# A change to a kernel

A Trainium2 kernel in raw Bass. Each change is traced through the code before it is run; then its result is given, and at the end why.

## The inputs

From the reference program:

~~~python
D_MODEL = 1024
BATCH = 1
SEQ = 1024
DEPTH = 1
HEAD_DIM = 64
N_HEADS = D_MODEL // HEAD_DIM
N_HEADS_SB = N_HEADS // 2
N_HEADS_DIL = N_HEADS - N_HEADS_SB
D_SB = N_HEADS_SB * HEAD_DIM
D_DIL = N_HEADS_DIL * HEAD_DIM
D_IN = 3 * D_SB + 3 * D_DIL
D_FF = 2816
DILATED_PATTERNS = ((128, 1), (512, 4), (2048, 16))
BLOCK = 128
ROPE_THETA = 10000.0
RMS_EPS = 1e-6
HALF_STEP = 0.5
kernel_name = 'hybrid_stickbreak_dilated_macaron'
_drawn_inputs = setup_inputs
def setup_inputs(seed: int = 0) -> dict:
    key = jax.random.key(seed)
    ks = jax.random.split(key, 16)
    def normal(k, shape, scale):
        return jax.random.normal(k, shape, jnp.float32) * scale
    def gain(k, shape):
        return 1.0 + 0.02 * jax.random.normal(k, shape, jnp.float32)
    dm, df = D_MODEL ** -0.5, D_FF ** -0.5
    return {
        'x': normal(ks[0], (BATCH, SEQ, D_MODEL), 1.0),
        'ffn1_norm': gain(ks[1], (DEPTH, D_MODEL)),
        'ffn1_w_gate': normal(ks[2], (DEPTH, D_MODEL, D_FF), dm),
        'ffn1_w_up': normal(ks[3], (DEPTH, D_MODEL, D_FF), dm),
        'ffn1_w_down': normal(ks[4], (DEPTH, D_FF, D_MODEL), df),
        'mix_norm': gain(ks[5], (DEPTH, D_MODEL)),
        'w_in': normal(ks[6], (DEPTH, D_MODEL, D_IN), dm),
        'sb_out_norm': gain(ks[7], (DEPTH, D_SB)),
        'dil_out_norm': gain(ks[8], (DEPTH, D_DIL)),
        'w_out': normal(ks[9], (DEPTH, D_MODEL, D_MODEL), dm),
        'ffn2_norm': gain(ks[10], (DEPTH, D_MODEL)),
        'ffn2_w_gate': normal(ks[11], (DEPTH, D_MODEL, D_FF), dm),
        'ffn2_w_up': normal(ks[12], (DEPTH, D_MODEL, D_FF), dm),
        'ffn2_w_down': normal(ks[13], (DEPTH, D_FF, D_MODEL), df),
        'final_norm': gain(ks[14], (D_MODEL,)),
    }
def setup_inputs(seed=0):
    import zlib
    import numpy as np
    out = dict(_drawn_inputs(seed))
    spreads = {}
    factors = {'ffn1_norm': 5.052,
     'sb_out_norm': 5.703,
     'dil_out_norm': 5.956,
     'ffn2_norm': 8.0,
     'final_norm': 2.873}
    for name, (base, spread) in spreads.items():
        noise = np.random.default_rng([zlib.crc32(name.encode()), seed]).standard_normal(out[name].shape)
        drawn = base * np.exp(spread * noise) if base else spread * noise
        out[name] = jnp.asarray(drawn.astype(out[name].dtype))
    for name, factor in factors.items():
        out[name] = (out[name] * factor).astype(out[name].dtype)
    return out
~~~

## The kernel

This version passes the check below. Parts that the changes do not touch are left out, as marked.

~~~python
from contextlib import ExitStack
import numpy as np
import concourse.bass as bass
from concourse import mybir
F32 = mybir.dt.float32
F32R = mybir.dt.float32r
ALU = mybir.AluOpType
ACT = mybir.ActivationFunctionType
P = 128
SEQ = 1024
D = 1024
DFF = 2816
HEAD = 64
HALF = 512
TT = SEQ // P
KT = D // P
CH = 2
NCH = DFF // (CH * P)
PAIRS = 4
GROUP = D // 2
EPS = 1e-6
SCALE = HEAD ** -0.5
NEG = -1e30
# ... lines 24 to 33 left out
    for half in range(2):
# ... lines 35 to 50 left out
    for half in range(2):
# ... lines 52 to 65 left out
    for half in range(2):
# ... lines 67 to 75 left out
def address(eng, value):
    return value if isinstance(value, int) else eng.snap(value)
def ffn_block(nc, b, sem, tag, w_gate, w_up, w_down, x_dram, x_loaded_from, x_store, final):
    with ExitStack() as ctx:
        def sb(name, shape, dt=F32):
            return ctx.enter_context(nc.sbuf_tensor(f"{tag}_{name}", shape, dt))
# ... lines 82 to 117 left out
        BANK_Y = 4
# ... lines 119 to 319 left out
STEPS = 8
QG = 256
SB_KIND, DIL_KIND = 0, 1
HALVES = 6
V, Q, K = 0, 1, 2
PRODUCTS = ((V, 0), (V, 1), (Q, 0), (K, 0), (Q, 1), (K, 1))
UNITS = ((2, 2), (1, 2, 1), (2, 2, 2, 2), (1, 2, 2, 2, 1), (4, 4), (1, 2, 1), (1, 1, 1, 1), (1, 1, 1, 2, 3))
ENDS = {1: 0, 2: 1, 3: 2, 4: 3, 6: 4, 7: 5}
V_TURN = {2: 0, 3: 1}
TURNS = 22
def turn_index(s, j, v_turn):
    n = sum(u % 4 + 1 for u in range(s)) + j
    if v_turn:
        n += sum(1 for u in V_TURN if u < s) + (s in V_TURN)
    return n
def units_between(s, j):
    start = sum(map(sum, UNITS[:s])) + sum(UNITS[s][:j])
    return start, start + UNITS[s][j]
def mixer_norm_block(nc, b, sem):
    with ExitStack() as ctx:
        b.scaled = ctx.enter_context(nc.sbuf_tensor("mix_scaled", [P, 4, D], F32))
# ... lines 341 to 343 left out
        def _(act):
            norm_scalar(act, norm, b, None)
        @block.vector
        def _(dve):
            norm_vector(dve, norm, b)
        @block.tensor
        def _(pe):
            norm_tensor(pe, norm, b)
def heads_block(nc, b, sem, w_in, ident, neg_mask, log_count, cos, sin, o_dram):
    with ExitStack() as ctx:
        def sb(name, shape, dt=F32):
            return ctx.enter_context(nc.sbuf_tensor(f"heads_{name}", shape, dt))
# ... lines 356 to 358 left out
        qk_hi = [[sb(f"{n}_hi{kind}", [P, SEQ], F32R) for n in "qk"] for kind in range(2)]
        qk_lo = [[sb(f"{n}_lo{kind}", [P, SEQ], F32R) for n in "qk"] for kind in range(2)]
# ... lines 361 to 370 left out
        rot_in, rot_swap, rot_out = sb("rot_in", [P, HALF]), sb("rot_swap", [P, HALF]), sb("rot_out", [P, HALF])
# ... lines 372 to 378 left out
        proj_ready, proj_free = sem("proj_ready"), sem("proj_free")
        sb_hi_done = sem("sb_qk_hi_done")
        rot_swapped, rot_cos, rot_sin, rot_sum = (sem(f"rot_{n}") for n in ("swapped", "cos", "sin", "sum"))
        rot_hi_done, rot_split = sem("rot_hi_done"), sem("rot_split")
# ... lines 383 to 387 left out
        turned, turn_hi_done, turn_split = sem("turned"), sem("turn_hi_done"), sem("turn_split")
# ... lines 389 to 391 left out
        BANK_PV, BANK_TURN, BANK_PROJ = 4, 5, 7
        z = [b.ps[:, 2 * a:2 * a + 2, :].rearrange("p a c -> p (a c)") for a in range(2)]
        def pair_of(it, kind, ahead):
            k = kind + ahead
            return it + k // 2, k % 2
        def run(it, kind):
            return 2 * it + kind
        @block.sync
        def _(sp):
            def load_weights(it, kind, piece):
                n = 3 * kind + piece
                slot = n % 2
                first = address(sp, (6 * it + n) * P)
                sp.wait_ge(w_split, 2 + 6 * it + n - 1)
                sp.dma_start(w_raw[slot][:, :, :], w_in[bass.ds(first, P), :].rearrange(
                    "p (k c) -> p k c", k=KT)).then_inc(w_loaded[slot], 16)
            def store_head(it, kind, head):
                rows = slice(head * HEAD, (head + 1) * HEAD)
                first = address(sp, kind * GROUP + it * P + head * HEAD)
                sp.wait_ge(o_copied, 1 + STEPS * run(it, kind) + 4 * head + 4)
                sp.dma_start(o_dram[bass.ds(first, HEAD), :], o_stage[rows, :]
                             ).then_inc(o_stored[head], 16)
            def one_run(it, kind, project=True, more=True):
                it1, kind1 = pair_of(it, kind, 1)
                it2, kind2 = pair_of(it, kind, 2)
                if project:
                    load_weights(it1, kind1, K)
                if more:
                    load_weights(it2, kind2, V)
                store_head(it, kind, 0)
                if more:
                    load_weights(it2, kind2, Q)
                store_head(it, kind, 1)
            sp.sem_inc(w_split, 2)
            for dst, src in ((neg_f, neg_mask), (log_count_sb, log_count), (cos_sb, cos), (sin_sb, sin)):
                sp.dma_start(dst[:, :], src[:, :]).then_inc(tables_loaded, 16)
            load_weights(0, 0, V)
            load_weights(0, 0, Q)
            load_weights(0, 0, K)
            load_weights(0, 1, V)
            load_weights(0, 1, Q)
            sp.sem_inc(o_stored[0], 16)
            sp.sem_inc(o_stored[1], 16)
            with sp.Fori(0, PAIRS - 1) as it:
                one_run(it, SB_KIND)
# ... lines 437 to 442 left out
        def _(pool):
            def products(it, s):
                for a in range(2):
                    nk = P * (2 * (s % 4) + a + 1)
                    beta = weight[s % 2][a][:, SEQ - nk:SEQ]
                    pool.wait_ge(products_ready, 2 * STEPS * it + 2 * s + a + 1)
                    pool.tensor_tensor(beta, beta, stay[s % 2][a][:, SEQ - nk + 1:SEQ + 1], ALU.mult
                                       ).then_inc(sb_weights, 1)
            def rotate_cos(it, j):
                half = PRODUCTS[j][1]
                n = 4 * it + j - 2
                pool.wait_ge(proj_free, 1 + HALVES * run(it, DIL_KIND) + j + 1)
                pool.wait_ge(rot_split, 1 + n)
                pool.tensor_tensor(rot_out[:, :], rot_in[:, :], cos_sb[:, half * HALF:(half + 1) * HALF],
                                   ALU.mult).then_inc(rot_cos, 1)
            def step(it, kind, s, project=True, last=False):
                it1, kind1 = pair_of(it, kind, 1)
                if s < STEPS - 1:
                    if kind == SB_KIND:
                        products(it, s + 1)
                elif not last and kind1 == SB_KIND:
                    products(it1, 0)
                if project and kind1 == DIL_KIND and ENDS.get(s, 0) >= 2:
                    rotate_cos(it1, ENDS[s])
            def one_run(it, kind, project=True, last=False):
                for s in range(STEPS):
                    step(it, kind, s, project, last)
# ... lines 470 to 477 left out
        def _(act):
            def split_weights(it, kind, piece):
                n = 3 * kind + piece
                slot = n % 2
                act.wait_ge(w_loaded[slot], 16 * (3 * it + n // 2 + 1))
                done = {Q: 0, K: 2, V: -1}[piece]
                if not (piece == V and isinstance(it, int) and run(it, kind) == 0):
                    act.wait_ge(proj_ready, 1 + HALVES * run(it, kind) + done)
                act.activation(w_hi[slot][:, :, :], w_raw[slot][:, :, :], ACT.Copy).then_inc(w_hi_done, 1)
            def gates(it, s, a):
                nk = P * (2 * (s % 4) + a + 1)
                keys = slice(SEQ - nk, SEQ)
                act.wait_ge(z_ready, 1 + 2 * STEPS * run(it, SB_KIND) + 2 * s + a + 1)
                if not (isinstance(it, int) and it == 0 and s == 0):
                    act.wait_ge(turned, stage_free(it, SB_KIND, s))
                act.activation(weight[s % 2][a][:, keys], z[a][:, 0:nk], ACT.Sigmoid, scale=SCALE)
                act.activation(stay[s % 2][a][:, keys], z[a][:, 0:nk], ACT.Sigmoid, scale=-SCALE
                               ).then_inc(gates_ready, 1)
            def exponentials(it, s, a):
                nk = P * (2 * (s % 4) + a + 1)
                keys = slice(SEQ - nk, SEQ)
                c = 2 * (s % 2) + a
                act.wait_ge(dil_negmax, 2 * STEPS * it + 2 * s + a + 1)
                act.activation(weight[s % 2][a][:, keys], weight[s % 2][a][:, keys], ACT.Exp, scale=SCALE,
                               bias=neg_max[:, c:c + 1], accum_out=row_sum[:, c:c + 1]).then_inc(dil_exp, 1)
            def elementwise(it, kind, s, a):
                if kind == SB_KIND:
                    gates(it, s, a)
                else:
                    exponentials(it, s, a)
            def weights_hi(it, kind, s, j, v_turn):
                n = 2 + TURNS * run(it, kind) + turn_index(s, j, v_turn)
                bank = BANK_TURN + turn_index(s, j, v_turn) % 2
                if j == 0:
                    act.wait_ge(pv_ready, 1 + STEPS * run(it, kind) + s)
                act.wait_ge(turned, n + 1)
                for dst, cols in turn_parts(wt_hi, s, j):
                    last = act.activation(dst, b.ps[:, bank, cols], ACT.Copy)
                last.then_inc(turn_hi_done, 1)
            def v_hi_part(it, kind, half, n, bank):
                act.wait_ge(turned, n + 1)
                act.activation(v_both[kind][:, 4 * half:4 * half + 4, :, 0:HEAD],
                               b.ps[:, bank, :].rearrange("p (t h c) -> p t h c", h=2, c=HEAD), ACT.Copy
                               ).then_inc(turn_hi_done, 1)
            def projected(it, kind, j):
                piece, half = PRODUCTS[j]
                cols = slice(half * HALF, (half + 1) * HALF)
                act.wait_ge(proj_ready, 1 + HALVES * run(it, kind) + j + 1)
                if piece == V:
                    act.activation(v_turned[:, :], b.ps[:, BANK_PROJ, :], ACT.Copy).then_inc(proj_free, 1)
                elif kind == SB_KIND:
                    act.activation(qk_hi[kind][piece - 1][:, cols], b.ps[:, BANK_PROJ, :], ACT.Copy
                                   ).then_inc(sb_hi_done, 1)
                else:
                    act.wait_ge(rot_split, 1 + 4 * it + j - 2)
                    act.activation(rot_in[:, :], b.ps[:, BANK_PROJ, :], ACT.Copy).then_inc(proj_free, 1)
                    act.wait_ge(proj_free, 1 + HALVES * run(it, kind) + j + 1)
                    for head in range(2):
                        for part in range(2):
                            src = head * HEAD + part * 32
                            dst = head * HEAD + (1 - part) * 32
                            act.dma_start(rot_swap[dst:dst + 32, :], rot_in[src:src + 32, :]
                                          ).then_inc(rot_swapped, 16)
            def rotated_hi(it, j):
                piece, half = PRODUCTS[j]
                act.wait_ge(rot_sum, 4 * it + j - 2 + 1)
                act.activation(qk_hi[DIL_KIND][piece - 1][:, half * HALF:(half + 1) * HALF], rot_out[:, :],
                               ACT.Copy).then_inc(rot_hi_done, 1)
            def values_low(it, kind, s):
                act.wait_ge(pv_ready, 1 + STEPS * run(it, kind) + s + 1)
                act.activation(o_low[:, :], b.ps[HEAD:P, BANK_PV, 0:QG], ACT.Copy).then_inc(o_low_done, 1)
            def step(it, kind, s, project=True, last=False):
                it1, kind1 = pair_of(it, kind, 1)
                it2, kind2 = pair_of(it, kind, 2)
                nit, nkind, ns = (it, kind, s + 1) if s < STEPS - 1 else (it1, kind1, 0)
                ahead = not (last and s == STEPS - 1)
                if ahead:
                    elementwise(nit, nkind, ns, 0)
                if s > 0:
                    values_low(it, kind, s - 1)
                if project and s == 3:
                    split_weights(it1, kind1, K)
                if project and s in V_TURN:
                    i = turn_index(s, -1, True)
                    v_hi_part(it1, kind1, V_TURN[s], 2 + TURNS * run(it, kind) + i, BANK_TURN + i % 2)
                for j in range(s % 4 + 1):
                    weights_hi(it, kind, s, j, project)
                    if j == 0 and ahead:
                        elementwise(nit, nkind, ns, 1)
                    if j == 1 and s == 7 and more_after(it, project):
                        split_weights(it2, kind2, V)
                if s == 0 and kind == DIL_KIND:
                    rotated_hi(it, 5)
                if project and kind1 == DIL_KIND and s > 0 and ENDS.get(s - 1, 0) >= 2:
                    rotated_hi(it1, ENDS[s - 1])
                if project and s == 0:
                    split_weights(it1, kind1, Q)
                if project and s in ENDS:
                    projected(it1, kind1, ENDS[s])
                if s == STEPS - 1:
                    values_low(it, kind, s)
            def one_run(it, kind, project=True, last=False):
                for s in range(STEPS):
                    step(it, kind, s, project, last)
            split_weights(0, 0, V)
            split_weights(0, 0, Q)
            for j in range(HALVES):
                projected(0, 0, j)
                if j < 2:
                    v_hi_part(0, 0, j, j, BANK_TURN + j)
                if j == 1:
                    split_weights(0, 0, K)
                if j == 4:
                    split_weights(0, 1, V)
            elementwise(0, SB_KIND, 0, 0)
            elementwise(0, SB_KIND, 0, 1)
            with act.Fori(0, PAIRS - 1) as it:
# ... lines 595 to 599 left out
        def _(dve):
            def split_weights(it, kind, piece):
                n = 3 * kind + piece
                slot = n % 2
                dve.wait_ge(w_hi_done, 6 * it + n + 1)
                dve.tensor_tensor(w_lo[slot][:, :, :], w_raw[slot][:, :, :], w_hi[slot][:, :, :].bitcast(F32),
                                  ALU.subtract).then_inc(w_split, 1)
# ... lines 607 to 611 left out
            def masked_max(it, s, a):
                i = 2 * (s % 4) + a
                nk = P * (i + 1)
                keys = slice(SEQ - nk, SEQ)
                c = 2 * (s % 2) + a
                dve.wait_ge(z_ready, 1 + 2 * STEPS * run(it, DIL_KIND) + 2 * s + a + 1)
                dve.wait_ge(turned, stage_free(it, DIL_KIND, s))
                dve.wait_ge(tables_loaded, 16 * 4)
                dve.sem_inc(scores_seen, 1)
                dve.tensor_tensor_reduce(weight[s % 2][a][:, keys], z[a][:, 0:nk], log_count_sb[:, keys], 1.0,
                                         -3e38, ALU.add, ALU.max, row_max[:, c:c + 1]).then_inc(dil_max, 1)
                dve.wait_ge(dil_max, 2 * STEPS * it + 2 * s + a + 1)
                dve.tensor_scalar(neg_max[:, c:c + 1], row_max[:, c:c + 1], -SCALE, None, ALU.mult
                                  ).then_inc(dil_negmax, 1)
            def normalize(it, s, a):
                nk = P * (2 * (s % 4) + a + 1)
                keys = slice(SEQ - nk, SEQ)
                c = 2 * (s % 2) + a
                n = 2 * STEPS * it + 2 * s + a + 1
                dve.wait_ge(dil_exp, n)
                dve.reciprocal(row_inv[:, c:c + 1], row_sum[:, c:c + 1]).then_inc(dil_inv, 1)
                dve.wait_ge(dil_inv, n)
                dve.tensor_scalar(weight[s % 2][a][:, keys], weight[s % 2][a][:, keys], row_inv[:, c:c + 1], None,
                                  ALU.mult).then_inc(dil_weights, 1)
            def elementwise(it, kind, s, a):
                if kind == SB_KIND:
                    scan(it, s, a)
                else:
                    masked_max(it, s, a)
            def weights_lo(it, kind, s, j, v_turn):
                n = 2 + TURNS * run(it, kind) + turn_index(s, j, v_turn)
                bank = BANK_TURN + turn_index(s, j, v_turn) % 2
                dve.wait_ge(turn_hi_done, n + 1)
                for (dst, cols), (hi, _) in zip(turn_parts(wt_lo, s, j), turn_parts(wt_hi, s, j)):
                    last = dve.tensor_tensor(dst, b.ps[:, bank, cols], hi.bitcast(F32), ALU.subtract)
                last.then_inc(turn_split, 1)
            def v_lo_part(it, kind, half, n, bank):
                dve.wait_ge(turn_hi_done, n + 1)
                part = slice(4 * half, 4 * half + 4)
                dve.tensor_tensor(v_both[kind][:, part, :, HEAD:P],
                                  b.ps[:, bank, :].rearrange("p (t h c) -> p t h c", h=2, c=HEAD),
                                  v_both[kind][:, part, :, 0:HEAD].bitcast(F32), ALU.subtract
                                  ).then_inc(turn_split, 1)
            def values_out(it, kind, s):
                head, g = s // 4, s % 4
                rows = slice(head * HEAD, (head + 1) * HEAD)
                if g == 0:
                    dve.wait_ge(o_stored[head], 16 * (run(it, kind) + 1))
                dve.wait_ge(o_low_done, STEPS * run(it, kind) + s + 1)
                dve.tensor_tensor(o_stage[rows, g * QG:(g + 1) * QG], b.ps[0:HEAD, BANK_PV, 0:QG], o_low[:, :],
                                  ALU.add).then_inc(o_copied, 1)
            def projected_lo(it, j):
                piece, half = PRODUCTS[j]
                cols = slice(half * HALF, (half + 1) * HALF)
                dve.wait_ge(sb_hi_done, 4 * it + j - 2 + 1)
                dve.tensor_tensor(qk_lo[SB_KIND][piece - 1][:, cols], b.ps[:, BANK_PROJ, :],
                                  qk_hi[SB_KIND][piece - 1][:, cols].bitcast(F32), ALU.subtract
                                  ).then_inc(proj_free, 1)
            def rotate(it, j):
                half = PRODUCTS[j][1]
                cols = slice(half * HALF, (half + 1) * HALF)
                n = 4 * it + j - 2
                dve.wait_ge(rot_swapped, 64 * (n + 1))
                dve.tensor_tensor(rot_swap[:, :], rot_swap[:, :], sin_sb[:, cols], ALU.mult).then_inc(rot_sin, 1)
                dve.wait_ge(rot_sin, n + 1)
                dve.wait_ge(rot_cos, n + 1)
                dve.tensor_tensor(rot_out[:, :], rot_out[:, :], rot_swap[:, :], ALU.add).then_inc(rot_sum, 1)
            def rotated_lo(it, j):
                piece, half = PRODUCTS[j]
                cols = slice(half * HALF, (half + 1) * HALF)
                dve.wait_ge(rot_hi_done, 4 * it + j - 2 + 1)
                dve.tensor_tensor(qk_lo[DIL_KIND][piece - 1][:, cols], rot_out[:, :],
                                  qk_hi[DIL_KIND][piece - 1][:, cols].bitcast(F32), ALU.subtract
                                  ).then_inc(rot_split, 1)
            def step(it, kind, s, project=True, last=False):
                it1, kind1 = pair_of(it, kind, 1)
                it2, kind2 = pair_of(it, kind, 2)
                nit, nkind, ns = (it, kind, s + 1) if s < STEPS - 1 else (it1, kind1, 0)
                ahead = not (last and s == STEPS - 1)
                rot = None
                if s == 0 and kind == DIL_KIND:
                    rot = (it, 5)
                if project and kind1 == DIL_KIND and s > 0 and ENDS.get(s - 1, 0) >= 2:
                    rot = (it1, ENDS[s - 1])
                if ahead:
                    elementwise(nit, nkind, ns, 0)
                if s > 0:
                    values_out(it, kind, s - 1)
                if project and s == 3:
                    split_weights(it1, kind1, K)
                if project and s in V_TURN:
                    i = turn_index(s, -1, True)
                    v_lo_part(it1, kind1, V_TURN[s], 2 + TURNS * run(it, kind) + i, BANK_TURN + i % 2)
                for j in range(s % 4 + 1):
                    weights_lo(it, kind, s, j, project)
                    if j == 0 and ahead:
                        elementwise(nit, nkind, ns, 1)
                    if j == 1 and s == 7 and more_after(it, project):
                        split_weights(it2, kind2, V)
                if ahead and nkind == DIL_KIND:
                    normalize(nit, ns, 0)
                if rot:
                    rotate(*rot)
                if ahead and nkind == DIL_KIND:
                    normalize(nit, ns, 1)
                if rot:
                    rotated_lo(*rot)
                if project and s == 0:
                    split_weights(it1, kind1, Q)
                if project and kind1 == SB_KIND and ENDS.get(s, 0) >= 2:
                    projected_lo(it1, ENDS[s])
                if s == STEPS - 1:
                    values_out(it, kind, s)
            def one_run(it, kind, project=True, last=False):
                for s in range(STEPS):
                    step(it, kind, s, project, last)
# ... lines 728 to 731 left out
                for a in range(2):
                    ones = dve.memset(stay[s][a][:, SEQ:SEQ + 1], 1.0)
            ones.then_inc(tables_ready, 1)
            split_weights(0, 0, V)
            split_weights(0, 0, Q)
            for j in range(HALVES):
                if j < 2:
                    v_lo_part(0, 0, j, j, BANK_TURN + j)
                else:
                    projected_lo(0, j)
                if j == 1:
                    split_weights(0, 0, K)
                if j == 4:
                    split_weights(0, 1, V)
            elementwise(0, SB_KIND, 0, 0)
            elementwise(0, SB_KIND, 0, 1)
            with dve.Fori(0, PAIRS - 1) as it:
# ... lines 749 to 753 left out
        def _(pe):
            def project(it, kind, u0, u1):
                for u in range(u0, u1):
                    j, k = u // KT, u % KT
                    piece, half = PRODUCTS[j]
                    n = 3 * kind + piece
                    hi, lo = w_hi[n % 2], w_lo[n % 2]
                    cols = slice(half * HALF, (half + 1) * HALF)
                    out = b.ps[:, BANK_PROJ, :]
                    if k == 0:
                        pe.wait_ge(w_split, 2 + 6 * it + n + 1)
                        pe.wait_ge(proj_free, 1 + HALVES * run(it, kind) + j)
                    pe.matmul(out, hi[:, k, :], b.xn_hi[:, k, cols], start=(k == 0), stop=False)
                    pe.matmul(out, hi[:, k, :], b.xn_lo[:, k, cols], start=False, stop=False)
                    last = pe.matmul(out, lo[:, k, :], b.xn_hi[:, k, cols], start=False, stop=(k == KT - 1))
                    if k == KT - 1:
                        last.then_inc(proj_ready, 1)
            def scores(it, kind, s):
                head, g = s // 4, s % 4
                rows = slice(head * HEAD, (head + 1) * HEAD)
                (q_hi, k_hi), (q_lo, k_lo) = qk_hi[kind], qk_lo[kind]
                if s in (0, 2):
                    if kind == SB_KIND:
                        pe.wait_ge(proj_free, 1 + HALVES * run(it, kind) + (4 if s == 0 else 6))
                    else:
                        pe.wait_ge(rot_split, 1 + 4 * it + (2 if s == 0 else 4))
                for a in range(2):
                    i = 2 * g + a
                    nk = P * (i + 1)
                    if s > 0 or kind == DIL_KIND:
                        before = (it, kind, s - 1) if s > 0 else (it, SB_KIND, STEPS - 1)
                        if before[1] == SB_KIND:
                            pe.wait_ge(gates_ready, 2 * STEPS * before[0] + 2 * before[2] + a + 1)
                        else:
                            pe.wait_ge(dil_max, 2 * STEPS * before[0] + 2 * before[2] + a + 1)
                    elif not (isinstance(it, int) and it == 0):
                        pe.wait_ge(dil_max, 2 * STEPS * it - 2 + a + 1)
                    qt = slice(i * P, (i + 1) * P)
                    for c0 in range(0, nk, HALF):
                        c1 = min(nk, c0 + HALF)
                        out = z[a][:, c0:c1]
                        pe.matmul(out, q_hi[rows, qt], k_hi[rows, c0:c1], start=True, stop=False)
                        if kind == SB_KIND and c1 == nk:
                            pe.matmul(z[a][:, nk - P:nk], ident_r[:, :], neg_r[:, :], start=False, stop=False)
                        pe.matmul(out, q_hi[rows, qt], k_lo[rows, c0:c1], start=False, stop=False)
                        last = pe.matmul(out, q_lo[rows, qt], k_hi[rows, c0:c1], start=False, stop=True)
                    last.then_inc(z_ready, 1)
            def turn_weights(it, kind, s, j, v_turn):
# ... lines 802 to 805 left out
                        pe.wait_ge(sb_weights, 2 * STEPS * it + 2 * s + 2)
                    else:
                        pe.wait_ge(dil_weights, 2 * STEPS * it + 2 * s + 2)
                pe.wait_ge(turn_split, 2 + TURNS * run(it, kind) + n - 1)
                for kk in range(2):
                    for a in range(2):
                        key, i = 2 * j + kk, 2 * g + a
# ... lines 813 to 817 left out
                                            weight[s % 2][a][:, col:col + P], b.ident[:, :])
                last.then_inc(turned, 1)
            def turn_v(it, kind, half, bank, before):
                pe.wait_ge(proj_free, 1 + HALVES * run(it, kind) + half + 1)
                if before is not None:
                    pe.wait_ge(turn_split, before)
                for t in range(4):
                    last = pe.transpose(b.ps[:, bank, t * P:(t + 1) * P], v_turned[:, t * P:(t + 1) * P],
                                        b.ident[:, :])
                last.then_inc(turned, 1)
            def weighted_values(it, kind, s, j, v_turn):
                head, g = s // 4, s % 4
                pe.wait_ge(turn_split, 2 + TURNS * run(it, kind) + turn_index(s, j, v_turn) + 1)
                if j == 0:
                    pe.wait_ge(o_copied, 1 + STEPS * run(it, kind) + s)
                for k in (2 * j, 2 * j + 1):
                    end = k == 2 * g + 1
                    cols = slice(P, QG) if end else slice(0, QG)
                    out, v = b.ps[:, BANK_PV, cols], v_both[kind][:, k, head, :]
                    pe.matmul(out, v, wt_hi[:, k, cols], start=(k == 0), stop=False)
                    last = pe.matmul(out, v, wt_lo[:, k, cols], start=False, stop=end)
                if end:
                    last.then_inc(pv_ready, 1)
            def step(it, kind, s, proj=True, last=False):
                it1, kind1 = pair_of(it, kind, 1)
                nit, nkind, ns = (it, kind, s + 1) if s < STEPS - 1 else (it1, kind1, 0)
                if not (last and s == STEPS - 1):
                    scores(nit, nkind, ns)
                if s > 0:
                    weighted_values(it, kind, s - 1, (s - 1) % 4, proj)
                if proj and s in V_TURN:
                    i = turn_index(s, -1, True)
                    turn_v(it1, kind1, V_TURN[s], BANK_TURN + i % 2, 2 + TURNS * run(it, kind) + i - 1)
                for j in range(s % 4 + 1):
                    if proj:
                        project(it1, kind1, *units_between(s, j))
                    turn_weights(it, kind, s, j, proj)
                    if j > 0:
                        weighted_values(it, kind, s, j - 1, proj)
                if proj:
                    project(it1, kind1, *units_between(s, s % 4 + 1))
                if s == STEPS - 1:
                    weighted_values(it, kind, s, s % 4, proj)
            def one_run(it, kind, proj=True, last=False):
                for s in range(STEPS):
                    step(it, kind, s, proj, last)
# ... lines 864 to 869 left out
            pe.wait_ge(tables_ready, 1)
            for j in range(HALVES):
                project(0, 0, KT * j, KT * (j + 1))
                if j < 2:
                    turn_v(0, 0, j, BANK_TURN + j, None)
            scores(0, SB_KIND, 0)
            with pe.Fori(0, PAIRS - 1) as it:
                one_run(it, SB_KIND)
# ... lines 878 to 880 left out
def stage_free(it, kind, s):
    v_turn = not (isinstance(it, int) and it == PAIRS - 1 and kind == DIL_KIND)
    if s < 2:
        n = turn_index(s + STEPS - 2, (s - 2) % 4, True) + 1 - TURNS
    else:
        n = turn_index(s - 2, (s - 2) % 4, v_turn) + 1
    return 2 + TURNS * (2 * it + kind) + n
def more_after(it, project):
    return project and not (isinstance(it, int) and it == PAIRS - 1)
def turn_parts(dst, s, j):
    if j < s % 4:
        return [(dst[:, 2 * j:2 * j + 2, :], slice(0, 2 * QG))]
    return [(dst[:, 2 * j, :], slice(0, QG)), (dst[:, 2 * j + 1, P:QG], slice(QG + P, 2 * QG))]
def output_block(nc, b, sem, o_dram, x_dram, w_out, group_gain):
    with ExitStack() as ctx:
        def sb(name, shape, dt=F32):
            return ctx.enter_context(nc.sbuf_tensor(f"out_{name}", shape, dt))
# ... lines 898 to 911 left out
        BANK_SUM = 6
# ... lines 913 to 998 left out
    half = HEAD // 2
# ... lines 1000 to 1012 left out
def build(nc, a, out):
    x_dram = nc.dram_tensor("x_between", [SEQ, D], F32, kind="Internal").ap()
    o_dram = nc.dram_tensor("o_between", [D, SEQ], F32, kind="Internal").ap()
    with ExitStack() as ctx:
        def sem(name):
            return ctx.enter_context(nc.semaphore(name))
        def sb(name, shape, dt=F32):
            return ctx.enter_context(nc.sbuf_tensor(name, shape, dt))
        b = Buffers()
        b.ps = ctx.enter_context(nc.psum_tensor("banks", [P, 8, HALF], F32))
# ... lines 1023 to 1035 left out
            def _(dve):
                dve.memset(b.eps[:, :], EPS).then_inc(eps_set, 1)
        with nc.sbuf_tensor("x_first", [P, TT, D], F32) as x_first:
# ... lines 1039 to 1044 left out
        heads_block(nc, b, sem, a["w_in"], None, a["neg_c"], a["log_count_c"], a["cos_c"], a["sin_c"], o_dram)
        with (nc.sbuf_tensor("x_second", [P, TT, D], F32) as x_second,
              nc.sbuf_tensor("final_gain_sb", [P, D], F32) as final_gain):
# ... lines 1048 to 1057 left out
def kernel(**inputs):
# ... lines 1059 to 1061 left out
    def feature_tiles(v):
        return np.ascontiguousarray(v.reshape(-1, P).T)
    def column_blocks(w, width):
        return w.reshape(KT, P, -1, width).transpose(2, 1, 0, 3).reshape(-1, KT * width)
    i = {k: np.asarray(v) for k, v in inputs.items()}
    arrays = {
        "x": i["x"].reshape(SEQ, D),
        "ffn1_norm": feature_tiles(i["ffn1_norm"]),
        "mix_norm": feature_tiles(i["mix_norm"]),
        "group_norm": feature_tiles(np.concatenate([i["sb_out_norm"][0], i["dil_out_norm"][0]])),
        "ffn2_norm": feature_tiles(i["ffn2_norm"]),
# ... lines 1073 to 1076 left out
        arrays[name] = i[name][0]
    for name in ("ffn1_w_gate", "ffn1_w_up", "ffn2_w_gate", "ffn2_w_up"):
        arrays[name] = column_blocks(i[name][0], CH * P)
    blocks = column_blocks(i["w_in"][0], P).reshape(2, 3, PAIRS, P, D)
    arrays["w_in"] = blocks[:, [2, 0, 1]].transpose(2, 0, 1, 3, 4).reshape(-1, D)
    arrays = {f"in_{k}": np.ascontiguousarray(v) for k, v in arrays.items()}
    a = {k[3:]: nc.dram_tensor(k, v.shape, F32, kind="ExternalInput").ap() for k, v in arrays.items()}
    out = nc.dram_tensor("out_dram", [SEQ, D], F32, kind="ExternalOutput").ap()
# ... lines 1085 to 1088 left out
~~~

## The check

Each version is built for the chip and then run in the instruction-level simulator with its race detector on. The run must end, and the outputs must be finite and agree with the reference within bounds. A version can fail by a data race, a semaphore race, a deadlock, NaN or inf, wrong values, a read of memory that it has not written, or a refusal by the build. The simulator fills memory that was never written with NaN and refuses most reads of bytes that still belong to an earlier tile. The race detector takes semaphore waits and drains, with what follows from them, as order. Queue order serves between TensorE's matmuls and transposes, except in the row-tile case below; on another engine it does not order a compute instruction's write after an earlier compute instruction's read, whatever the distance. It also counts as data races, when nothing orders them, two engines on one PSUM bank and 32-partition quadrant, reads included; two matmuls from different row tiles of one tiling mode into one bank and quadrant; and two Pool instructions in which different Q7 cores both read or both write the same 16 partitions, the cores being counted from each operand's start partition. A wait on an engine's compute instruction covers its earlier compute instructions. Most reads of SBUF or PSUM bytes last written under another tensor's name are refused, padding included.

## Change 1, to the kernel above

~~~diff
--- before.py
+++ after.py
@@ -321,17 +321,20 @@
 QG = 256
 SB_KIND, DIL_KIND = 0, 1
 HALVES = 6
-V, Q, K = 0, 1, 2
-PRODUCTS = ((V, 0), (V, 1), (Q, 0), (K, 0), (Q, 1), (K, 1))
+Q, K, V = 0, 1, 2
+PRODUCTS = ((Q, 0), (K, 0), (Q, 1), (K, 1), (V, 0), (V, 1))
+ROTATED = 4
 UNITS = ((2, 2), (1, 2, 1), (2, 2, 2, 2), (1, 2, 2, 2, 1), (4, 4), (1, 2, 1), (1, 1, 1, 1), (1, 1, 1, 2, 3))
 ENDS = {1: 0, 2: 1, 3: 2, 4: 3, 6: 4, 7: 5}
-V_TURN = {2: 0, 3: 1}
 TURNS = 22
 def turn_index(s, j, v_turn):
-    n = sum(u % 4 + 1 for u in range(s)) + j
-    if v_turn:
-        n += sum(1 for u in V_TURN if u < s) + (s in V_TURN)
-    return n
+    return 1 + sum(u % 4 + 1 for u in range(s)) + j + (v_turn and s == STEPS - 1)
+def v_turned_in(it, kind, s, project):
+    if s == 0:
+        return it, kind, 1
+    if s == STEPS - 1 and project:
+        return it + (kind + 1) // 2, (kind + 1) % 2, 0
+    return None
 def units_between(s, j):
     start = sum(map(sum, UNITS[:s])) + sum(UNITS[s][:j])
     return start, start + UNITS[s][j]
@@ -415,21 +418,21 @@
                 it1, kind1 = pair_of(it, kind, 1)
                 it2, kind2 = pair_of(it, kind, 2)
                 if project:
-                    load_weights(it1, kind1, K)
+                    load_weights(it1, kind1, V)
                 if more:
-                    load_weights(it2, kind2, V)
+                    load_weights(it2, kind2, Q)
                 store_head(it, kind, 0)
                 if more:
-                    load_weights(it2, kind2, Q)
+                    load_weights(it2, kind2, K)
                 store_head(it, kind, 1)
             sp.sem_inc(w_split, 2)
             for dst, src in ((neg_f, neg_mask), (log_count_sb, log_count), (cos_sb, cos), (sin_sb, sin)):
                 sp.dma_start(dst[:, :], src[:, :]).then_inc(tables_loaded, 16)
-            load_weights(0, 0, V)
             load_weights(0, 0, Q)
             load_weights(0, 0, K)
-            load_weights(0, 1, V)
+            load_weights(0, 0, V)
             load_weights(0, 1, Q)
+            load_weights(0, 1, K)
             sp.sem_inc(o_stored[0], 16)
             sp.sem_inc(o_stored[1], 16)
             with sp.Fori(0, PAIRS - 1) as it:
@@ -450,7 +453,7 @@
                                        ).then_inc(sb_weights, 1)
             def rotate_cos(it, j):
                 half = PRODUCTS[j][1]
-                n = 4 * it + j - 2
+                n = ROTATED * it + j
                 pool.wait_ge(proj_free, 1 + HALVES * run(it, DIL_KIND) + j + 1)
                 pool.wait_ge(rot_split, 1 + n)
                 pool.tensor_tensor(rot_out[:, :], rot_in[:, :], cos_sb[:, half * HALF:(half + 1) * HALF],
@@ -462,7 +465,7 @@
                         products(it, s + 1)
                 elif not last and kind1 == SB_KIND:
                     products(it1, 0)
-                if project and kind1 == DIL_KIND and ENDS.get(s, 0) >= 2:
+                if project and kind1 == DIL_KIND and ENDS.get(s, HALVES) < ROTATED:
                     rotate_cos(it1, ENDS[s])
             def one_run(it, kind, project=True, last=False):
                 for s in range(STEPS):
@@ -480,8 +483,8 @@
                 n = 3 * kind + piece
                 slot = n % 2
                 act.wait_ge(w_loaded[slot], 16 * (3 * it + n // 2 + 1))
-                done = {Q: 0, K: 2, V: -1}[piece]
-                if not (piece == V and isinstance(it, int) and run(it, kind) == 0):
+                done = {Q: -2, K: 0, V: 3}[piece]
+                if not (piece != V and isinstance(it, int) and run(it, kind) == 0):
                     act.wait_ge(proj_ready, 1 + HALVES * run(it, kind) + done)
                 act.activation(w_hi[slot][:, :, :], w_raw[slot][:, :, :], ACT.Copy).then_inc(w_hi_done, 1)
             def gates(it, s, a):
@@ -506,7 +509,7 @@
                 else:
                     exponentials(it, s, a)
             def weights_hi(it, kind, s, j, v_turn):
-                n = 2 + TURNS * run(it, kind) + turn_index(s, j, v_turn)
+                n = 1 + TURNS * run(it, kind) + turn_index(s, j, v_turn)
                 bank = BANK_TURN + turn_index(s, j, v_turn) % 2
                 if j == 0:
                     act.wait_ge(pv_ready, 1 + STEPS * run(it, kind) + s)
@@ -526,10 +529,10 @@
                 if piece == V:
                     act.activation(v_turned[:, :], b.ps[:, BANK_PROJ, :], ACT.Copy).then_inc(proj_free, 1)
                 elif kind == SB_KIND:
-                    act.activation(qk_hi[kind][piece - 1][:, cols], b.ps[:, BANK_PROJ, :], ACT.Copy
+                    act.activation(qk_hi[kind][piece][:, cols], b.ps[:, BANK_PROJ, :], ACT.Copy
                                    ).then_inc(sb_hi_done, 1)
                 else:
-                    act.wait_ge(rot_split, 1 + 4 * it + j - 2)
+                    act.wait_ge(rot_split, 1 + ROTATED * it + j)
                     act.activation(rot_in[:, :], b.ps[:, BANK_PROJ, :], ACT.Copy).then_inc(proj_free, 1)
                     act.wait_ge(proj_free, 1 + HALVES * run(it, kind) + j + 1)
                     for head in range(2):
@@ -540,8 +543,8 @@
                                           ).then_inc(rot_swapped, 16)
             def rotated_hi(it, j):
                 piece, half = PRODUCTS[j]
-                act.wait_ge(rot_sum, 4 * it + j - 2 + 1)
-                act.activation(qk_hi[DIL_KIND][piece - 1][:, half * HALF:(half + 1) * HALF], rot_out[:, :],
+                act.wait_ge(rot_sum, ROTATED * it + j + 1)
+                act.activation(qk_hi[DIL_KIND][piece][:, half * HALF:(half + 1) * HALF], rot_out[:, :],
                                ACT.Copy).then_inc(rot_hi_done, 1)
             def values_low(it, kind, s):
                 act.wait_ge(pv_ready, 1 + STEPS * run(it, kind) + s + 1)
@@ -556,22 +559,20 @@
                 if s > 0:
                     values_low(it, kind, s - 1)
                 if project and s == 3:
-                    split_weights(it1, kind1, K)
-                if project and s in V_TURN:
+                    split_weights(it1, kind1, V)
+                if v_turned_in(it, kind, s, project):
                     i = turn_index(s, -1, True)
-                    v_hi_part(it1, kind1, V_TURN[s], 2 + TURNS * run(it, kind) + i, BANK_TURN + i % 2)
+                    v_hi_part(*v_turned_in(it, kind, s, project), 1 + TURNS * run(it, kind) + i, BANK_TURN + i % 2)
                 for j in range(s % 4 + 1):
                     weights_hi(it, kind, s, j, project)
                     if j == 0 and ahead:
                         elementwise(nit, nkind, ns, 1)
                     if j == 1 and s == 7 and more_after(it, project):
-                        split_weights(it2, kind2, V)
-                if s == 0 and kind == DIL_KIND:
-                    rotated_hi(it, 5)
-                if project and kind1 == DIL_KIND and s > 0 and ENDS.get(s - 1, 0) >= 2:
+                        split_weights(it2, kind2, Q)
+                if project and kind1 == DIL_KIND and ENDS.get(s - 1, HALVES) < ROTATED:
                     rotated_hi(it1, ENDS[s - 1])
                 if project and s == 0:
-                    split_weights(it1, kind1, Q)
+                    split_weights(it1, kind1, K)
                 if project and s in ENDS:
                     projected(it1, kind1, ENDS[s])
                 if s == STEPS - 1:
@@ -579,16 +580,16 @@
             def one_run(it, kind, project=True, last=False):
                 for s in range(STEPS):
                     step(it, kind, s, project, last)
-            split_weights(0, 0, V)
             split_weights(0, 0, Q)
+            split_weights(0, 0, K)
             for j in range(HALVES):
                 projected(0, 0, j)
-                if j < 2:
-                    v_hi_part(0, 0, j, j, BANK_TURN + j)
-                if j == 1:
-                    split_weights(0, 0, K)
+                if j == 2:
+                    split_weights(0, 0, V)
+                if j == 3:
+                    split_weights(0, 1, Q)
                 if j == 4:
-                    split_weights(0, 1, V)
+                    v_hi_part(0, 0, 0, 0, BANK_TURN + 1)
             elementwise(0, SB_KIND, 0, 0)
             elementwise(0, SB_KIND, 0, 1)
             with act.Fori(0, PAIRS - 1) as it:
@@ -639,7 +640,7 @@
                 else:
                     masked_max(it, s, a)
             def weights_lo(it, kind, s, j, v_turn):
-                n = 2 + TURNS * run(it, kind) + turn_index(s, j, v_turn)
+                n = 1 + TURNS * run(it, kind) + turn_index(s, j, v_turn)
                 bank = BANK_TURN + turn_index(s, j, v_turn) % 2
                 dve.wait_ge(turn_hi_done, n + 1)
                 for (dst, cols), (hi, _) in zip(turn_parts(wt_lo, s, j), turn_parts(wt_hi, s, j)):
@@ -663,14 +664,14 @@
             def projected_lo(it, j):
                 piece, half = PRODUCTS[j]
                 cols = slice(half * HALF, (half + 1) * HALF)
-                dve.wait_ge(sb_hi_done, 4 * it + j - 2 + 1)
-                dve.tensor_tensor(qk_lo[SB_KIND][piece - 1][:, cols], b.ps[:, BANK_PROJ, :],
-                                  qk_hi[SB_KIND][piece - 1][:, cols].bitcast(F32), ALU.subtract
+                dve.wait_ge(sb_hi_done, ROTATED * it + j + 1)
+                dve.tensor_tensor(qk_lo[SB_KIND][piece][:, cols], b.ps[:, BANK_PROJ, :],
+                                  qk_hi[SB_KIND][piece][:, cols].bitcast(F32), ALU.subtract
                                   ).then_inc(proj_free, 1)
             def rotate(it, j):
                 half = PRODUCTS[j][1]
                 cols = slice(half * HALF, (half + 1) * HALF)
-                n = 4 * it + j - 2
+                n = ROTATED * it + j
                 dve.wait_ge(rot_swapped, 64 * (n + 1))
                 dve.tensor_tensor(rot_swap[:, :], rot_swap[:, :], sin_sb[:, cols], ALU.mult).then_inc(rot_sin, 1)
                 dve.wait_ge(rot_sin, n + 1)
@@ -679,9 +680,9 @@
             def rotated_lo(it, j):
                 piece, half = PRODUCTS[j]
                 cols = slice(half * HALF, (half + 1) * HALF)
-                dve.wait_ge(rot_hi_done, 4 * it + j - 2 + 1)
-                dve.tensor_tensor(qk_lo[DIL_KIND][piece - 1][:, cols], rot_out[:, :],
-                                  qk_hi[DIL_KIND][piece - 1][:, cols].bitcast(F32), ALU.subtract
+                dve.wait_ge(rot_hi_done, ROTATED * it + j + 1)
+                dve.tensor_tensor(qk_lo[DIL_KIND][piece][:, cols], rot_out[:, :],
+                                  qk_hi[DIL_KIND][piece][:, cols].bitcast(F32), ALU.subtract
                                   ).then_inc(rot_split, 1)
             def step(it, kind, s, project=True, last=False):
                 it1, kind1 = pair_of(it, kind, 1)
@@ -689,25 +690,23 @@
                 nit, nkind, ns = (it, kind, s + 1) if s < STEPS - 1 else (it1, kind1, 0)
                 ahead = not (last and s == STEPS - 1)
                 rot = None
-                if s == 0 and kind == DIL_KIND:
-                    rot = (it, 5)
-                if project and kind1 == DIL_KIND and s > 0 and ENDS.get(s - 1, 0) >= 2:
+                if project and kind1 == DIL_KIND and ENDS.get(s - 1, HALVES) < ROTATED:
                     rot = (it1, ENDS[s - 1])
                 if ahead:
                     elementwise(nit, nkind, ns, 0)
                 if s > 0:
                     values_out(it, kind, s - 1)
                 if project and s == 3:
-                    split_weights(it1, kind1, K)
-                if project and s in V_TURN:
+                    split_weights(it1, kind1, V)
+                if v_turned_in(it, kind, s, project):
                     i = turn_index(s, -1, True)
-                    v_lo_part(it1, kind1, V_TURN[s], 2 + TURNS * run(it, kind) + i, BANK_TURN + i % 2)
+                    v_lo_part(*v_turned_in(it, kind, s, project), 1 + TURNS * run(it, kind) + i, BANK_TURN + i % 2)
                 for j in range(s % 4 + 1):
                     weights_lo(it, kind, s, j, project)
                     if j == 0 and ahead:
                         elementwise(nit, nkind, ns, 1)
                     if j == 1 and s == 7 and more_after(it, project):
-                        split_weights(it2, kind2, V)
+                        split_weights(it2, kind2, Q)
                 if ahead and nkind == DIL_KIND:
                     normalize(nit, ns, 0)
                 if rot:
@@ -717,8 +716,8 @@
                 if rot:
                     rotated_lo(*rot)
                 if project and s == 0:
-                    split_weights(it1, kind1, Q)
-                if project and kind1 == SB_KIND and ENDS.get(s, 0) >= 2:
+                    split_weights(it1, kind1, K)
+                if project and kind1 == SB_KIND and ENDS.get(s, HALVES) < ROTATED:
                     projected_lo(it1, ENDS[s])
                 if s == STEPS - 1:
                     values_out(it, kind, s)
@@ -732,17 +731,17 @@
                 for a in range(2):
                     ones = dve.memset(stay[s][a][:, SEQ:SEQ + 1], 1.0)
             ones.then_inc(tables_ready, 1)
-            split_weights(0, 0, V)
             split_weights(0, 0, Q)
+            split_weights(0, 0, K)
             for j in range(HALVES):
-                if j < 2:
-                    v_lo_part(0, 0, j, j, BANK_TURN + j)
-                else:
+                if j < ROTATED:
                     projected_lo(0, j)
-                if j == 1:
-                    split_weights(0, 0, K)
+                if j == 2:
+                    split_weights(0, 0, V)
+                if j == 3:
+                    split_weights(0, 1, Q)
                 if j == 4:
-                    split_weights(0, 1, V)
+                    v_lo_part(0, 0, 0, 0, BANK_TURN + 1)
             elementwise(0, SB_KIND, 0, 0)
             elementwise(0, SB_KIND, 0, 1)
             with dve.Fori(0, PAIRS - 1) as it:
@@ -774,9 +773,9 @@
                 (q_hi, k_hi), (q_lo, k_lo) = qk_hi[kind], qk_lo[kind]
                 if s in (0, 2):
                     if kind == SB_KIND:
-                        pe.wait_ge(proj_free, 1 + HALVES * run(it, kind) + (4 if s == 0 else 6))
+                        pe.wait_ge(proj_free, 1 + HALVES * run(it, kind) + (2 if s == 0 else 4))
                     else:
-                        pe.wait_ge(rot_split, 1 + 4 * it + (2 if s == 0 else 4))
+                        pe.wait_ge(rot_split, 1 + ROTATED * it + (2 if s == 0 else 4))
                 for a in range(2):
                     i = 2 * g + a
                     nk = P * (i + 1)
@@ -806,7 +805,7 @@
                         pe.wait_ge(sb_weights, 2 * STEPS * it + 2 * s + 2)
                     else:
                         pe.wait_ge(dil_weights, 2 * STEPS * it + 2 * s + 2)
-                pe.wait_ge(turn_split, 2 + TURNS * run(it, kind) + n - 1)
+                pe.wait_ge(turn_split, 1 + TURNS * run(it, kind) + n - 1)
                 for kk in range(2):
                     for a in range(2):
                         key, i = 2 * j + kk, 2 * g + a
@@ -818,7 +817,7 @@
                                             weight[s % 2][a][:, col:col + P], b.ident[:, :])
                 last.then_inc(turned, 1)
             def turn_v(it, kind, half, bank, before):
-                pe.wait_ge(proj_free, 1 + HALVES * run(it, kind) + half + 1)
+                pe.wait_ge(proj_free, 1 + HALVES * run(it, kind) + ROTATED + half + 1)
                 if before is not None:
                     pe.wait_ge(turn_split, before)
                 for t in range(4):
@@ -827,7 +826,7 @@
                 last.then_inc(turned, 1)
             def weighted_values(it, kind, s, j, v_turn):
                 head, g = s // 4, s % 4
-                pe.wait_ge(turn_split, 2 + TURNS * run(it, kind) + turn_index(s, j, v_turn) + 1)
+                pe.wait_ge(turn_split, 1 + TURNS * run(it, kind) + turn_index(s, j, v_turn) + 1)
                 if j == 0:
                     pe.wait_ge(o_copied, 1 + STEPS * run(it, kind) + s)
                 for k in (2 * j, 2 * j + 1):
@@ -845,9 +844,9 @@
                     scores(nit, nkind, ns)
                 if s > 0:
                     weighted_values(it, kind, s - 1, (s - 1) % 4, proj)
-                if proj and s in V_TURN:
+                if v_turned_in(it, kind, s, proj):
                     i = turn_index(s, -1, True)
-                    turn_v(it1, kind1, V_TURN[s], BANK_TURN + i % 2, 2 + TURNS * run(it, kind) + i - 1)
+                    turn_v(*v_turned_in(it, kind, s, proj), BANK_TURN + i % 2, 1 + TURNS * run(it, kind) + i - 1)
                 for j in range(s % 4 + 1):
                     if proj:
                         project(it1, kind1, *units_between(s, j))
@@ -870,8 +869,8 @@
             pe.wait_ge(tables_ready, 1)
             for j in range(HALVES):
                 project(0, 0, KT * j, KT * (j + 1))
-                if j < 2:
-                    turn_v(0, 0, j, BANK_TURN + j, None)
+                if j == ROTATED:
+                    turn_v(0, 0, 0, BANK_TURN + 1, None)
             scores(0, SB_KIND, 0)
             with pe.Fori(0, PAIRS - 1) as it:
                 one_run(it, SB_KIND)
@@ -884,7 +883,7 @@
         n = turn_index(s + STEPS - 2, (s - 2) % 4, True) + 1 - TURNS
     else:
         n = turn_index(s - 2, (s - 2) % 4, v_turn) + 1
-    return 2 + TURNS * (2 * it + kind) + n
+    return 1 + TURNS * (2 * it + kind) + n
 def more_after(it, project):
     return project and not (isinstance(it, int) and it == PAIRS - 1)
 def turn_parts(dst, s, j):
~~~

### Trace

1. Hunks in order.
   - Constants: `Q, K, V = 0, 1, 2`, `PRODUCTS` reordered, `ROTATED = 4`, `V_TURN` removed. `turn_index` starts at 1 with an extra 1 in step 7. `v_turned_in` is new.
   - Sync: load order becomes Q, K, V (`w_raw`, `w_loaded`, `w_split`).
   - Pool: `n = ROTATED * it + j` and the `ENDS` guard.
   - ACT: `done` table, skip condition, turn base 1, `qk_hi` index, `rot_split`/`rot_sum` counts, V parts moved to steps 7 and 0, prologue order.
   - DVE: mirror of ACT (`w_lo`, `qk_lo`, `rot_*`, `turn_split`).
   - PE: `scores` thresholds, `turn_v` threshold on `proj_free`, its place, prologue.
   - `stage_free`: base 1.

2. Turn numbering. `sum(u % 4 + 1)` over steps 0..6 is 1+2+3+4+1+2+3 = 16.
   - In step 0, `turn_index(0, -1, True)` is 0 (V half 1), and `j = 0` gives 1. Step 6 ends at 1+13+2 = 16. In step 7 the V half is 1+16-1+1 = 17, and j = 0..3 gives 18..21. That is 22 turns, equal to `TURNS`.
   - The prologue makes one turn (global index 0, bank 6). Run 0 then begins at global index 1 in bank 5, so banks alternate across run borders, because 22 is even.
   - In the last run without projection, step 7 gives 17..20, and nothing follows. The numbering is consistent.

3. `stage_free`. For s = 0 it is 1 + 22·run + (16 + 1 - 22) = 22·run - 4. Turn 16 of the previous run has global index 1 + 22(run-1) + 16, and its count is one more: 22·run - 4. Equal. For s = 1 the last turn is 21, giving 1 + 22·run, also right.

4. Could `v_turned`, a single buffer, be overwritten early? `projected(.., 4)` writes it in step 6, and PE reads it in step 7. ACT's `v_hi_part` in step 7 waits on `turned` before `projected(.., 5)` at that step's end rewrites it. Half 1 is read in the next run's step 0, where ACT's `v_hi_part` again waits on `turned` before the next write in step 6. Closed by `act.wait_ge(turned, n + 1)`.

5. Zero-valued wait: `turn_v` in step 0 of run 0 has `before` = 1 + 0 + 0 - 1 = 0. Bank 5 has had no turn yet, so nothing needs waiting for, and the value is met at once.

6. Weight slots, `slot = n % 2` with n = 3·kind + piece: Q0 slot 0, K0 slot 1, V0 slot 0, Q1 slot 1, K1 slot 0, V1 slot 1. V takes the slot of Q of its own run. Q's last product is now j = 2 (`(Q, 1)`), so V's split must follow three products: `V: 3`. K follows the previous run's V (done 0), and Q follows the previous run's K, which ends with product 3 (done -2). The thresholds protect the right bytes.

7. Prologue: does the split of V block? ACT does `projected(0, 0, 2)`, which waits `proj_ready` ≥ 1+0+2+1 = 4, then `split_weights(0, 0, V)`, which waits 1+0+3 = 4. Met. At j = 3, `split_weights(0, 1, Q)` waits 1+6-2 = 5, equal to the wait of `projected(0, 0, 3)`. PE's product 4 then waits for V's split and `proj_free` ≥ 5, supplied by four `projected_lo`. Then `turn_v` waits `proj_free` ≥ 6, supplied by ACT's copy. The prologue proceeds.

8. In the loop, does each split precede its need without waiting on later work? Cumulative `UNITS` sums: 4, 8, 16, 24, 32, 36, 40, 48. With KT = 8, products end in steps 1, 2, 3, 4, 6, 7, matching `ENDS`. K in step 0 waits for all of the earlier run's products: already issued. Q in step 7 waits for four products of the next run (unit 31, step 4): already issued.

9. V in step 3 is `split_weights(it1, kind1, V)`. For run 0 (SB, it = 0) it1 = 0, kind1 = 1, run = 1, so ACT waits `proj_ready` ≥ 1+6+3 = 10. With the starting value 1 that the counts of `projected` imply, the prologue brings it to 7. Steps 0..2 issue units 0..15, products 0 and 1, so it is 9 on entering step 3. The tenth comes from product 2, units 16..23, by `if k == KT - 1: last.then_inc(proj_ready, 1)` at unit 23.

10. Where does PE issue unit 23? `UNITS[3]` = (1, 2, 2, 2, 1): units 16; 17-18; 19-20; 21-22; 23. The last is in `project(it1, kind1, *units_between(s, s % 4 + 1))`, after the whole j loop of step 3. Can PE run through that loop while ACT waits?
   - At j = 1 PE issues units 17-18 and `turn_weights`, then `weighted_values(it, kind, 3, 0, proj)`.
   - That waits `turn_split` ≥ 1 + 0 + `turn_index(3, 0, ..)` + 1. `turn_index(3, 0, ..)` = 1+6+0 = 7, so the value is 9.
   - Turn 7 of step 3 is split by DVE's `weights_lo(.., 3, 0, ..)`, which waits `turn_hi_done` ≥ 9, from ACT's `weights_hi(.., 3, 0, ..)`.
   - In ACT's `step` that call stands after `if project and s == 3: split_weights(it1, kind1, V)`.

11. Does another way out exist? ACT's queue is strict FIFO per the Trainium skill's TensorE page, so a blocked wait there holds `weights_hi`. DVE likewise has `split_weights(it1, kind1, V)` before `weights_lo(3, 0)` and waits on `w_hi_done`, which only the blocked ACT instruction raises. PE starts matmuls in program order, so unit 23 cannot pass the stuck `weighted_values`. The cycle is: ACT waits for unit 23; PE waits for `turn_split` 9; DVE waits for ACT. The old K split in this place needed only products 0 and 1 (`K: 2`), ended in step 2; that difference is what opens the cycle.

12. Left-out lines: part of `turn_weights` and the initial semaphore increments are not printed. The printed `weighted_values` wait already suffices. A starting `proj_ready` above 1 would make the `projected` waits pass before their products.

13. Rotation, briefly: `ENDS.get(s - 1, HALVES) < ROTATED` gives steps 2..5 for j = 0..3, and n = 4·it + j is contiguous. Removing `rotated_hi(it, 5)` drops nothing needed, since product 5 is now V. Score thresholds 2 and 4 match Q0, K0 and Q1, K1.

14. Weighing: buffers and counts hold, and no race appears before step 3 of the first run. There the three engines wait on each other on every schedule. The forecast is a deadlock in the first loop trip.

Verdict before the run: it deadlocks (chance of passing: 3 in 100).

### Result

The version deadlocked.

~~~text
DeadlockException: Deadlock detected!
simulate(): machine quiescent with 8 timeline(s) still parked — deadlock:
  Core 0: DVE waits for ACT, ACT waits for PE, PE waits for DVE.
  The program has branches, so an instruction said to be still to come may never run.
  Core 0: DVE is stuck at I-4334 (TensorTensor, kernel.py:606): w_hi_done (Sem151) is 5 and must be >= 6. ACT I-3346 (Activation, kernel.py:489) adds 1 on each pass of its loop, and ACT is stuck in that loop at I-3445; 7 more instructions would add to it.
  Core 0: ACT is stuck at I-3445 (Activation, kernel.py:489): proj_ready (Sem153) is 9 and must be >= 10. PE I-5573 (Matmult, kernel.py:767) adds 1 on each pass of its loop, and PE is stuck in that loop at I-5712; 17 more instructions would add to it.
  Core 0: PE is stuck at I-5712 (RegisterAlu, just before kernel.py:836): turn_split (Sem174) is 8 and must be >= 9. DVE I-4241 (TensorTensor, kernel.py:652) adds 1 on each pass of its loop, and DVE is stuck in that loop at I-4334; 86 more instructions would add to it.
  Core 0: PL is stuck at I-3168 (TensorTensor, kernel.py:452): products_ready (Sem164) is 9 and must be >= 10. DVE I-4233 (TensorScalarPtr, kernel.py:612) adds 1 on each pass of its loop, and DVE is stuck in that loop at I-4334; 29 more instructions would add to it.
  Core 0: SP is stuck at I-10955 (FusedRegOps, just before kernel.py:415): o_copied (Sem177) is 4 and must be >= 5. DVE I-4271 (
~~~

## Trying a fix

Steps 9 to 11 found this cycle. `ACT` needs `proj_ready` 10 with 9 present, `PE` needs `turn_split` 9 with 8 present, and `DVE` needs `w_hi_done` 6 with 5 present. The V split has to follow product 2, so both engines must place it after step 3.

~~~diff
--- before.py
+++ after.py
@@ -559,5 +559,5 @@
                 if s > 0:
                     values_low(it, kind, s - 1)
-                if project and s == 3:
+                if project and s == 4:
                     split_weights(it1, kind1, V)
                 if v_turned_in(it, kind, s, project):
@@ -697,5 +697,5 @@
                 if s > 0:
                     values_out(it, kind, s - 1)
-                if project and s == 3:
+                if project and s == 4:
                     split_weights(it1, kind1, V)
                 if v_turned_in(it, kind, s, project):
~~~

Unit 23 is issued at the end of step 3 and needs only splits already made, so the V split in step 4 can proceed. V is first needed by unit 32 in step 5. The split order Q, K, V and every count stay as they were, and the load of the next K merely follows the later split. The remaining risk is a fault after step 3 that the deadlock hid, in the rotation or the moved V turns; their recount shows none. Chance of passing: 90 in 100.

The patched version gave wrong values.

~~~text
output 0 (1, 1024, 1024): relative error 9.393e-01 (under 2e-2 is asked for); farthest at (0, 498, 65): 6.082287311553955 for -8.02433967590332
~~~

### A second try, on top of the first

The deadlock is gone and its patch stands; a second fault that it hid now shows. The message gives only a relative error of 9.393e-01, with no race. `load_weights` takes block `n = 3 * kind + piece` from `w_in` at row `(6 * it + n) * P`. In `kernel`, `blocks[:, [2, 0, 1]]` still lays out the three pieces as V, Q, K, for the old `V, Q, K = 0, 1, 2`. Change 1 set `Q, K, V = 0, 1, 2` and left that line. So piece Q fetches the V block, K the Q block and V the K block, for both kinds and every pair. Scores and values use wrong projections while all counts remain right. The host layout has to give Q, K, V, which is the order before the permutation. Mending it there keeps slots, waits and load order as they are.

~~~diff
--- before.py
+++ after.py
@@ -1078,5 +1078,5 @@
         arrays[name] = column_blocks(i[name][0], CH * P)
     blocks = column_blocks(i["w_in"][0], P).reshape(2, 3, PAIRS, P, D)
-    arrays["w_in"] = blocks[:, [2, 0, 1]].transpose(2, 0, 1, 3, 4).reshape(-1, D)
+    arrays["w_in"] = blocks.transpose(2, 0, 1, 3, 4).reshape(-1, D)
     arrays = {f"in_{k}": np.ascontiguousarray(v) for k, v in arrays.items()}
     a = {k[3:]: nc.dram_tensor(k, v.shape, F32, kind="ExternalInput").ap() for k, v in arrays.items()}
~~~

Without the permutation, block 0 of each kind is Q, block 1 is K and block 2 is V, matching the new constants. The shape is unchanged, so no address, semaphore or space total moves. The previous run ended without a race or a deadlock, and this patch alters only input data. The remaining risk is another wrong value behind it, such as a V half in the wrong place; the bank and turn numbers recount correctly, so that risk is small. Chance of passing: 96 in 100.

The patched version passed the check.

The runs confirm both cures, the packing line by wrong values before it and a pass after it; nothing ran on a chip. The two step moves were not tested singly. The first try's "must place it after step 3" is false: the end of step 3, behind the `weights_hi` and `weights_lo` loops, would also serve. The change itself is kept whole.

## Why change 1 failed

The rule that decides the deadlock comes from the code and the message: a wait on an in-order engine may not stand before an instruction on which the awaited increment depends. Before the change, the K split in that place needed only products finished in step 2. With the strict FIFO of ACT and DVE that the Trainium skill's TensorE page states, a chip would hang too.

The second rule, from the code and the second run: piece numbers that address packed weights have to match the host's order. The old `V, Q, K = 0, 1, 2` agreed with `blocks[:, [2, 0, 1]]`. Semaphores count loads and do not see what is loaded, so no wait could catch the mismatch.

The trace in hindsight. Steps 9 to 11 decided the first fault, and the run bears them out. Step 14 is too broad in "buffers and counts hold": the counts and the reuse of the slots are right, but the contents of the weight buffers are wrong. The trace lists the new constants in step 1 and checks slots in step 6, yet never compares the pieces with the host's packing. It missed this second fault, which the deadlock hid and the patched version mends. The start value 1 of `proj_ready` in step 9 was inferred, its increment being left out; the first message settles it.

To carry over. When projection products are reordered, recompute for each moved split which product its wait needs and in which step that product ends, against the engines' program order. Check too that the host's packing follows the renumbered pieces.
